# A change to a kernel

A Trainium2 kernel in raw Bass. Each change is traced through the code before it is run; then its result is given, and at the end why.

## The inputs

From the reference program:

~~~python
D_MODEL = 1024
BATCH = 1
SEQ = 256
DEPTH = 2
DEC_BATCH = 8
DEC_SEQ = 4
PAST_LEN = 1024
PAGE_SIZE = 128
HEAD_DIM = 64
MIX_W = D_MODEL
N_HEADS = MIX_W // HEAD_DIM
GLA_HEADS = N_HEADS // 4
GM_HEADS = N_HEADS // 4
SB_HEADS = N_HEADS - GLA_HEADS - GM_HEADS
GLA_W = GLA_HEADS * HEAD_DIM
GM_W = GM_HEADS * HEAD_DIM
SB_W = SB_HEADS * HEAD_DIM
GLA_LOWRANK = 16
GLA_TAU = 16.0
GLA_CHUNK = 64
GM_CHUNK = 128
SB_BLOCK = 128
SB_BIAS_INIT = -6.0
D_FF = ((8 * D_MODEL // 3 + 127) // 128) * 128
N_COND = 9
MACARON_W = 0.5
EPS = 1e-6
IN_COLS = 4 * GLA_W + GLA_LOWRANK + 2 * GM_W + 3 * SB_W
kernel_name = "hymba_gla_gmlp_stickbreak_macaron_decode"
_drawn_inputs = setup_inputs
def setup_inputs(seed: int = 0) -> dict:
    key = jax.random.key(seed)
    ks = jax.random.split(key, 26)
    f32 = jnp.float32
    nrm = lambda k, shape, s: jax.random.normal(k, shape, f32) * s
    n_pages = PAST_LEN // PAGE_SIZE
    n_used = DEC_BATCH * n_pages
    n_pool = n_used + max(1, n_used // 4)
    perm = jax.random.permutation(ks[0], n_pool)
    page_table = perm[:n_used].reshape(DEC_BATCH, n_pages).astype(jnp.int32)
    return {
        "x_prompt": nrm(ks[1], (BATCH, SEQ, D_MODEL), 1.0),
        "x_sample": nrm(ks[2], (DEC_BATCH, DEC_SEQ, D_MODEL), 1.0),
        "c_prompt": nrm(ks[3], (BATCH, D_MODEL), 1.0),
        "c_sample": nrm(ks[4], (DEC_BATCH, D_MODEL), 1.0),
        "cache_sb_k": nrm(ks[5], (DEPTH, n_pool, PAGE_SIZE, SB_HEADS, HEAD_DIM), 1.0),
        "cache_sb_v": nrm(ks[6], (DEPTH, n_pool, PAGE_SIZE, SB_HEADS, HEAD_DIM), 1.0),
        "state_gla": nrm(ks[7], (DEPTH, DEC_BATCH, GLA_HEADS, HEAD_DIM, HEAD_DIM), 1.0),
        "page_table": page_table,
        "cond_w": nrm(ks[8], (DEPTH, D_MODEL, N_COND * D_MODEL), 0.5 * D_MODEL ** -0.5),
        "cond_b": nrm(ks[9], (DEPTH, N_COND * D_MODEL), 0.02),
        "norm_pre": 1.0 + nrm(ks[10], (DEPTH, 3, D_MODEL), 0.05),
        "norm_post": 1.0 + nrm(ks[11], (DEPTH, 3, D_MODEL), 0.05),
        "ffn_w_in": nrm(ks[12], (DEPTH, 2, D_MODEL, 2 * D_FF), D_MODEL ** -0.5),
        "ffn_w_out": nrm(ks[13], (DEPTH, 2, D_FF, D_MODEL), D_FF ** -0.5),
        "mix_w_in": nrm(ks[14], (DEPTH, D_MODEL, IN_COLS), D_MODEL ** -0.5),
        "mix_w_out": nrm(ks[15], (DEPTH, MIX_W, D_MODEL), MIX_W ** -0.5),
        "gla_w_gate2": nrm(ks[16], (DEPTH, GLA_LOWRANK, GLA_W), GLA_LOWRANK ** -0.5),
        "gla_b_gate": nrm(ks[17], (DEPTH, GLA_W), 0.1),
        "gla_norm": 1.0 + nrm(ks[18], (DEPTH, GLA_W), 0.05),
        "gm_ln_w": 1.0 + nrm(ks[19], (DEPTH, GM_W), 0.05),
        "gm_ln_b": nrm(ks[20], (DEPTH, GM_W), 0.02),
        "gm_ws": nrm(ks[21], (DEPTH, GM_HEADS, GM_CHUNK, GM_CHUNK), GM_CHUNK ** -0.5),
        "gm_bs": 1.0 + nrm(ks[22], (DEPTH, GM_HEADS, GM_CHUNK), 0.1),
        "sb_bias": SB_BIAS_INIT + nrm(ks[23], (DEPTH, SB_HEADS), 0.5),
    }
def setup_inputs(seed=0):
    import zlib
    import numpy as np
    out = dict(_drawn_inputs(seed))
    spreads = {}
    factors = {'gla_norm': 17.945,
     'gm_ln_b': 2.938,
     'sb_bias': 38.304,
     'cache_sb_k': 8.0,
     'cache_sb_v': 8.0,
     'gm_bs': 4.346}
    for name, (base, spread) in spreads.items():
        noise = np.random.default_rng([zlib.crc32(name.encode()), seed]).standard_normal(out[name].shape)
        drawn = base * np.exp(spread * noise) if base else spread * noise
        out[name] = __import__('jax').numpy.asarray(drawn.astype(out[name].dtype))
    for name, factor in factors.items():
        out[name] = (out[name] * factor).astype(out[name].dtype)
    return out
~~~

## The kernel

This version passes the check below. Parts that the changes do not touch are left out, as marked.

~~~python
from contextlib import ExitStack
import numpy as np
import concourse.bass as bass
from concourse import mybir
F32 = mybir.dt.float32
F32R = mybir.dt.float32r
I32 = mybir.dt.int32
ALU = mybir.AluOpType
ACT = mybir.ActivationFunctionType
ds = bass.ds
P = 128
EPS = 1e-6
# ... lines 13 to 17 left out
    def __init__(self, sem, per_layer, start=0):
        self.sem, self.per_layer, self.start = sem, per_layer, start
    def at(self, layer, k):
        return layer * self.per_layer + (self.start + k)
def decoder_step(nc, x_prompt, x_sample, c_prompt, c_sample, cache_sb_k, cache_sb_v, state_gla,
# ... lines 23 to 26 left out
    L, NPOOL, PAGE, SBH, HD = cache_sb_k.shape
    D = x_prompt.shape[2]
# ... lines 29 to 31 left out
    T = NP + NS
    KB = D // P
    KP = KB // 2
    FF = ffn_w_out.shape[2]
    FB = FF // P
# ... lines 37 to 39 left out
    GW = GH * HD
    SBW = SBH * HD
    LR = gla_w_gate2.shape[1]
# ... lines 43 to 47 left out
    GP = GH // 2
# ... lines 49 to 51 left out
    assert (L, D, NP, NS, FB, NPG, PAGE, PR, GP, PT_) == (2, 1024, 256, 32, 22, 8, 128, 4, 2, 2)
    GQ, GK, GV, GG, MU, MV, SK, SQ, SV = 0, 2, 4, 6, 8, 10, 12, 16, 20
    NF = 24
    LRC = 4 * GW
    N_IN, N_OUT, N_MI, N_MO = FB, 2 * KB, NF // 2, KB // 2
    POS_IN = [0, N_IN + N_OUT + N_MI + N_MO]
    POS_OUT = [N_IN, POS_IN[1] + N_IN]
    POS_MI = N_IN + N_OUT
    POS_MO = POS_MI + N_MI
    NW = POS_OUT[1] + N_OUT
    NCH = 3 * D // 256
    NPC = B * NPG // 4
    DP_C = [2 * NCH + 2 * NPC, 0, NCH]
    DP_K = 2 * NCH
    DP_V = DP_K + NPC
    ND = 3 * NCH + 2 * NPC
    NC0 = 2 * NCH // 3
    YB_OUT = [0, KB + 2 + N_MO + 2]
    YB_MO = KB + 2
    ctx = ExitStack()
    with ctx:
# ... lines 73 to 79 left out
        at = [BASE]
        def tile(name, shape, dt=F32, offset=None):
            words = int(np.prod(shape[1:]))
            here = at[0] if offset is None else offset
            t = nc.alloc_sbuf_tensor_at(name, shape, dt, offset=here)
            if offset is None:
                at[0] += -(-words * 4 // 32) * 32
            assert here + words * 4 <= TOP, (name, here, words)
            return t
# ... lines 89 to 102 left out
        vec = tile("vec", [P, P])
# ... lines 104 to 118 left out
        w2 = tile("w2", [LR, GW])
# ... lines 120 to 124 left out
        lr = tile("lr", [LR, T])
        eps = tile("eps", [P, 1])
        shared = at[0]
        h_hi = tile("h_hi", [P, FB, T], F32R, shared)
        h_lo = tile("h_lo", [P, FB, T], F32R, shared + FB * T * 4)
        sg = tile("sg", [P, 2, T], F32, shared + 2 * FB * T * 4)
        hf = tile("hf", [P, 2, T], F32, shared + 2 * FB * T * 4 + 2 * T * 4)
        ysq = tile("ysq", [P, 4, T], F32, shared + 2 * FB * T * 4)
        crow = tile("crow", [P, NCH // 2 * P], F32, shared + (2 * FB + 4) * T * 4)
        row_query = tile("row_query", [NS, SG, PR, 4, 2, TS], F32, shared + (2 * FB + 4) * T * 4 + NCH // 2 * P * 4)
        xsq = tile("xsq", [P, KB, T], F32, shared)
        xtok = tile("xtok", [P, 3, D], F32, shared)
        ctok = tile("ctok", [NC, D], F32, shared + 3 * D * 4)
        vrow = tile("vrow", [P, L, P], F32, shared + 4 * D * 4)
        at[0] = shared
# ... lines 140 to 142 left out
        g0 = at[0]
# ... lines 144 to 147 left out
        att = tile("att", [P, PT_, GP, 2, P])
        att_s = tile("att_s", [NS, GP, 2, NS])
        S = tile("S", [P, 2, GP, P])
# ... lines 151 to 158 stand in the diff
        sn = tile("sn", [P, SG, NKEY])
        a_rows = tile("a_rows", [P, NKEY])
# ... lines 161 to 164 left out
        at[0] = a_region
# ... lines 166 to 185 left out
        direct_used = signal("direct_used", ND, 4 + NC0)
# ... lines 187 to 195 left out
        cond_copied = signal("cond_copied", 3 * NCH // 2, 2 + NC0 // 2)
        cond_t = signal("cond_t", 3, 1)
        mod_ready = signal("mod_ready", 3, 1)
        gu_free = signal("gu_free", 2 * (N_IN + 2))
        silu_done = signal("silu_done", 2 * N_IN)
        h_ready = signal("h_ready", 2 * N_IN)
        yb_free = signal("yb_free", 2 * (KB + 2) + (N_MO + 2))
# ... lines 203 to 212 left out
        mix_evac = signal("mix_evac", N_MI + 2)
# ... lines 214 to 298 left out
        def _(sp):
            def weights(l, pos, j, slot, parts):
                sp.wait_ge(lo_done.sem, lo_done.at(l, 2 * pos - 2) + 2 * j)
                for h, src in enumerate(parts):
                    n = src.shape[1] * src.shape[2]
                    dst = raw[:, slot, 1024 * h:1024 * h + n].rearrange("p (k c) -> p k c", c=P)
                    sp.dma_start(dst, src).then_inc(raw_in[slot][h].sem, 16)
            def ffn_in(l, n, j, slot, source=None):
                source = l if source is None else source
                cols = [ffn_w_in[source, n, :, ds(j * P + h * FF, P)] if not isinstance(j, int)
                        else ffn_w_in[source, n, :, j * P + h * FF:j * P + h * FF + P] for h in (0, 1)]
                weights(l, POS_IN[n], j, slot, [c.rearrange("(k p) c -> p k c", p=P) for c in cols])
            def ffn_out(l, n, m, part, slot, q):
                rows = [(11 * part, 6), (11 * part + 6, 5)]
                weights(l, POS_OUT[n], q, slot, [
                    ffn_w_out[l, n, r * P:(r + k) * P, ds(m * P, P)].rearrange("(k p) c -> p k c", p=P)
                    for r, k in rows])
            def mix(l, w, pos, j, slot, col):
                weights(l, pos, j, slot, [w[l, :, ds(col + h * P, P)].rearrange("(k p) c -> p k c", p=P)
                                          for h in (0, 1)])
            def room(l, dp, c):
                sp.wait_ge(direct_used.sem, direct_used.at(l, dp - 3) + c)
            def cond_load(lc, col, slot):
                for k in range(4):
                    r0 = (slot % 2) * (D // 2) + k * P
                    src = cond_w[lc, r0:r0 + P, ds(col + (slot // 2) * 512, 512)]
                    sp.dma_start(direct[:, slot, 512 * k:512 * k + 512], src).then_inc(direct_in[slot].sem, 16)
            def cond(l, i, c, slot):
# ... lines 327 to 333 stand in the diff
            def page_loop(l, cache, dp):
                with sp.Fori(0, NPC // 4) as i:
                    for q in range(4):
                        _, found = nc.values_load_multi_w_load_instructions(
                            pages[0:1, ds(i * 16 + 4 * q, 4)], engines=[sp.engine], min_val=0,
                            max_val=NPOOL - 1,
                            skip_runtime_bounds_check_because="the table holds the pool's page numbers")
                        room(l, dp, i * 4 + q)
                        for t, page in enumerate(found):
# ... lines 343 to 372 stand in the diff
            for layer in range(L):
                for r, n, src in ((V_CB, 72, cond_b[layer].rearrange("(r p) -> r p", p=P)),
# ... lines 375 to 380 left out
                    sp.dma_start(vrow[r:r + n, layer, :], src).then_inc(rows_in.sem, 16)
            for i in range(PT_):
                sp.dma_start(xtok[:, i, :], x_prompt[0, i * P:i * P + P, :]).then_inc(rows_in.sem, 16)
            sp.dma_start(xtok[0:NS, 2, :], x_sample.rearrange("b t d -> (b t) d")).then_inc(rows_in.sem, 16)
            for s in range(2):
                ffn_in(0, 0, s, s)
            with sp.Fori(0, NC0 // 4) as i:
                for s in range(4):
                    sp.wait_ge(direct_used.sem, i * 4 + s + 1)
# ... lines 390 to 402 stand in the diff
                page_loop(l, cache_sb_v, DP_V)
                for s in range(2):
# ... lines 405 to 411 stand in the diff
            for i in range(PT_):
                sp.dma_start(y_prompt[0, i * P:i * P + P, :], xtok[:, i, :]).then_inc(y_out.sem, 16)
            sp.dma_start(y_sample.rearrange("b t d -> (b t) d"), xtok[0:NS, 2, :]).then_inc(y_out.sem, 16)
            sp.wait_ge(y_out.sem, 48)
        @block.tensor
        def _(pe):
# ... lines 418 to 427 left out
            def cond_chunk(l, x, dp, c, slot):
                k = direct_in[slot]
                pair, half = divmod(slot, 2)
                if l is None:
                    pe.wait_ge(k.sem, c * 64 + 64)
                else:
                    pe.wait_ge(k.sem, k.at(l, dp // 4 + 1) * 64 + c * 64)
                if half == 0:
                    if l is None:
                        pe.wait_ge(cond_copied.sem, c * 2 + pair + 1)
                    else:
                        pe.wait_ge(cond_copied.sem, cond_copied.at(l, 6 * x - 1 + pair) + c * 2)
                for kb in range(4):
                    for g in range(4):
                        last = pe.matmul(PS[32 * g:32 * g + 32, 6 + pair, 0:P],
                                         cT[:, 4 * half + kb, :],
                                         direct[:, slot, kb * 512 + g * P:kb * 512 + g * P + P],
                                         start=half == 0 and kb == 0, stop=half == 1 and kb == 3)
                last.then_inc(direct_used.sem, 1)
            def cond_turn(first=0):
                for q in range(first, NCH // 2):
                    last = pe.transpose(cond_sums[:, q * P:q * P + P], crow[:, q * P:q * P + P], ident[:, :])
                last.then_inc(cond_t.sem, 1)
# ... lines 451 to 462 left out
            def first_step(l, n, i):
                pos = POS_IN[n]
                pe.wait_ge(lo_done.sem, lo_done.at(l, 2 * pos + 2) + 8 * i)
                pe.wait_ge(gu_free.sem, gu_free.at(l, n * (N_IN + 2) + 1) + 4 * i)
                paired_products(0, (0, 2), lambda k: pe.wait_ge(a_ready.sem, a_ready.at(l, 2 * n * KP + k + 1)))\
                    .then_inc(w_used.sem, 1)
            def in_step(l, n, j, s):
                pos = POS_IN[n]
                par = s % 2
                for h in range(2):
                    pe.wait_ge(lo_done.sem, lo_done.at(l, 2 * pos + h + 1) + 2 * j)
                    if h == 0:
                        pe.wait_ge(gu_free.sem, gu_free.at(l, n * (N_IN + 2) + 1) + j)
                    last = products(PS[:, 2 * h + par, 0:T], par, 1024 * h, a_hi, a_lo, 0, KB, True, True)
                last.then_inc(w_used.sem, 1)
            def out_chunk(l, n, q, s):
                pos = POS_OUT[n]
                par, part, bank = s % 2, s % 2, (s // 2) % 2
                for h, (k, cnt) in enumerate(((0, 6), (6, 5))):
                    pe.wait_ge(lo_done.sem, lo_done.at(l, 2 * pos + h + 1) + 2 * q)
# ... lines 483 to 498 stand in the diff
                pe.wait_ge(cond_copied.sem, cond_copied.at(l, 6 * cond_in[0] + 6))
                cond_turn()
                with pe.Fori(NCH // 2 + 3, N_IN // 2) as i:
                    for s in range(2):
                        in_step(l, n, i * 2 + s, s)
                yb = YB_OUT[n]
# ... lines 505 to 511 stand in the diff
                        if first and s == 0:
                            pe.wait_ge(h_ready.sem, h_ready.at(l, n * N_IN + 11))
# ... lines 514 to 540 stand in the diff
                        pe.wait_ge(x_sq.sem, x_sq.at(l, seam * KP + k // 2 + 1))
                    last = pe.matmul(PS[:, 4, 0:T], ones[:, :], xsq[:, k, :], start=k == 0, stop=k == KB - 1)
                last.then_inc(ssx_done.sem, 1)
# ... lines 544 to 570 left out
            with pe.Fori(0, NC0 // 4) as i:
                for s in range(4):
                    cond_chunk(None, 0, 0, i, s)
# ... lines 574 to 582 stand in the diff
                            pe.wait_ge(mix_evac.sem, mix_evac.at(l, 1) + 2 * i)
                            last = paired_products(0, (0, 1), lambda k: pe.wait_ge(
                                a_ready.sem, a_ready.at(l, KP + k + 1)))
                        else:
                            for h in range(2):
                                pe.wait_ge(lo_done.sem, lo_done.at(l, 2 * POS_MI + h + 3) + 4 * i)
                                if h == 0:
# ... lines 590 to 595 stand in the diff
                    pe.matmul(PS[:, 7, 0:T], lrw_hi[:, k, :], a_lo[:, k, :], start=False, stop=False)
                    last = pe.matmul(PS[:, 7, 0:T], lrw_lo[:, k, :], a_hi[:, k, :], start=False, stop=k == KB - 1)
                last.then_inc(lr_sum.sem, 1)
                pe.wait_ge(mix_evac.sem, mix_evac.at(l, N_MI + 2))
# ... lines 600 to 624 left out
                with pe.Fori(0, SG) as i:
                    def turn(n):
                        q, t = divmod(n, 4)
# ... lines 628 to 634 left out
                    def score(n):
                        pe.wait_ge(kt_ready.sem, kt_ready.at(l, n + 1) + 4 * NPG * i)
                        smp, page = divmod(n, NPG)
# ... lines 638 to 641 left out
                        if n % 4 == 3:
                            last.then_inc(direct_used.sem, 1)
                    pe.wait_ge(bias_got.sem, bias_got.at(l, 1))
                    turn(0)
                    pe.wait_ge(q_staged.sem, q_staged.at(l, 1) + i)
                    pe.wait_ge(z_free.sem, z_free.at(l, 1) + i)
                    for n in range(4 * NPG):
                        if n + 1 < 4 * NPG:
                            turn(n + 1)
# ... lines 651 to 790 left out
                with pe.Fori(0, SG) as i:
# ... lines 792 to 797 left out
                    for smp in range(4):
                        for q in range(2):
# ... lines 800 to 809 left out
                            last.then_inc(direct_used.sem, 1)
# ... lines 811 to 821 left out
                for j in range(N_MO):
# ... lines 823 to 832 left out
                            last = pe.matmul(PS[:, 5, 0:T], ones[:, :], ysq[:, 2 * ((j - 1) % 2) + h, :], start=j == 1 and h == 0, stop=False)
                pe.wait_ge(yb_free.sem, yb_free.at(l, KB + 2 + 2 + N_MO))
# ... lines 835 to 842 stand in the diff
                sl, n = token_tile(i)
                for k in range(KB):
# ... lines 845 to 848 left out
        def _(act):
            def split(l, pos, i, s, kind="in", only=(0, 1)):
                for h, (at_, n) in enumerate(halves(kind)):
                    if h not in only:
                        continue
                    k = raw_in[s][h]
                    act.wait_ge(k.sem, k.at(l, pos // 2 + 1) * 16 + i * 16)
                    if h == 0:
                        act.wait_ge(w_used.sem, w_used.at(l, pos + s - 1) + 2 * i)
                    act.activation(w_hi[:, s, at_:at_ + n], raw[:, s, at_:at_ + n], ACT.Copy)\
                        .then_inc(hi_done.sem, 1)
            def ffn(l, n, after):
                pos, out = POS_IN[n], POS_OUT[n]
                def silu(j, s):
                    act.wait_ge(w_used.sem, w_used.at(l, pos + 1) + j)
                    act.wait_ge(gu_free.sem, gu_free.at(l, n * (N_IN + 2) + 1) + j)
                    act.activation(sg[:, s, :], PS[:, s, 0:T], ACT.Silu).then_inc(silu_done.sem, 1)
                act.preload_act_table_set(SILU_TABLES)
                with act.Fori(0, N_IN // 2 - 1) as i:
                    for s in range(2):
                        split(l, pos, i + 1, s)
                        silu(i * 2 + s, s)
                for s in range(2):
                    split(l, out, 0, s, "out")
                    silu(N_IN - 2 + s, s)
                act.drain()
                act.sem_inc(yb_free.sem, 2)
                act.preload_act_table_set(LOG_TABLES)
                def evac(m, s):
                    act.wait_ge(w_used.sem, w_used.at(l, out + 2) + 2 * m)
                    act.activation(Y[:, ds(m, 1), :] if not isinstance(m, int) else Y[:, m:m + 1, :],
                                   PS[:, s:s + 1, 0:T], ACT.Copy)
                    act.activation(ysq[:, s, :], PS[:, s, 0:T], ACT.Square).then_inc(yb_free.sem, 1)
                with act.Fori(0, KB // 2 - 1) as i:
                    for g in range(2):
                        for s in range(2):
                            split(l, out, 2 * i + 1 + g, s, "out")
                        evac(2 * i + g, g)
                for s in range(2):
                    split(l, out, KB - 1, s, "out")
                evac(KB - 2, 0)
                split(*after, 0, 0)
                evac(KB - 1, 1)
# ... lines 892 to 895 left out
            def scale_prompt(p, pair):
                for kb in (2 * pair, 2 * pair + 1):
                    last = act.activation(Y[:, kb, 0:NP], X[:, kb, 0:NP], ACT.Copy, scale=M[:, p, KB + kb, 0:1])
                return last
            def seam_post(l, k, after):
                act.wait_ge(ssy_done.sem, ssy_done.at(l, k + 1))
                if k == 0:
                    act.sem_inc(mix_evac.sem, 2)
                rsqrt(rstd[:, 0, :], PS[:, 5, 0:T], 1.0 / D).then_inc(std_y.sem, 1)
                split(*after, 0, 1, only=(0,))
                for j in range(KP):
                    act.wait_ge(x_upd.sem, x_upd.at(l, k * KP + j + 1))
                    act.activation(xsq[:, 2 * j:2 * j + 2, :], X[:, 2 * j:2 * j + 2, :], ACT.Square)\
                        .then_inc(x_sq.sem, 1)
                    last = scale_prompt((k + 1) % 3, j)
                last.then_inc(x_scaled.sem, 1)
                if k == 2:
                    split(*after, 0, 1, only=(1,))
            def pre(l, p, after=None):
                act.wait_ge(ssx_done.sem, ssx_done.at(l, p))
                rsqrt(rstd[:, 1, :], PS[:, 4, 0:T], 1.0 / D).then_inc(std_x.sem, 1)
                if after:
                    split(*after, 0, 1, only=(1,))
# ... lines 919 to 935 left out
            for s in range(2):
                split(0, POS_IN[0], 0, s)
            act.wait_ge(mod_ready.sem, 1)
# ... lines 939 to 941 left out
            with act.Fori(0, L) as l:
                pre(l, 0)
                ffn(l, 0, (l, POS_MI))
                seam_post(l, 0, (l, POS_MI))
                pre(l, 1, (l, POS_MI))
                act.wait_ge(small_in.sem, small_in.at(l, 1) * 64)
                act.wait_ge(zeroed.sem, zeroed.at(l, 1))
                act.activation(lrw_hi[:, :, 0:LR], lr_raw[:, :, :], ACT.Copy).then_inc(lrw_round.sem, 1)
                def mix_read(j, s):
                    act.wait_ge(w_used.sem, w_used.at(l, POS_MI + 1) + j)
                    out = Fm[:, 2 * j:2 * j + 2, :] if isinstance(j, int) else Fm[:, ds(2 * j, 2), :]
                    act.activation(out, PS[:, 2 * s:2 * s + 2, 0:T], ACT.Copy).then_inc(mix_evac.sem, 1)
                with act.Fori(0, N_MI // 2 - 1) as i:
                    for s in range(2):
                        split(l, POS_MI, i + 1, s)
# ... lines 957 to 961 left out
                act.activation(lr[:, :], PS[0:LR, 7, 0:T], ACT.Copy).then_inc(lr_ready.sem, 1)
# ... lines 963 to 1030 left out
                with act.Fori(0, SG) as i:
# ... lines 1032 to 1051 left out
                for j in range(N_MO):
                    if j < 2:
                        split(l, POS_MO, 1, j % 2)
                    elif j == 2:
                        split(l, POS_IN[1], 0, 0)
# ... lines 1057 to 1060 left out
                seam_post(l, 1, (l, POS_IN[1]))
                pre(l, 2, (l, POS_IN[1]))
                ffn(l, 1, (l + 1, POS_IN[0]))
                seam_post(l, 2, (l + 1, POS_IN[0]))
# ... lines 1065 to 1071 left out
        def _(dve):
            tt, ts_, stt, cp = dve.tensor_tensor, dve.tensor_scalar, dve.scalar_tensor_tensor, dve.tensor_copy
            def split(l, pos, i, s, kind="in", only=(0, 1)):
                for h, (at_, n) in enumerate(halves(kind)):
                    if h not in only:
                        continue
                    dve.wait_ge(hi_done.sem, hi_done.at(l, 2 * (pos + s) + h + 1) + 4 * i)
                    tt(w_lo[:, s, at_:at_ + n], raw[:, s, at_:at_ + n], w_hi[:, s, at_:at_ + n],
                       ALU.subtract).then_inc(lo_done.sem, 1)
            def copy_sums(used, i, pair, first=0):
                dve.wait_ge(direct_used.sem, used + 2 * pair + 2 + 4 * i)
                cp(crow[:, ds(i * 2 * P + (first + pair) * P, P)], PS[:, 6 + pair, 0:P]).then_inc(cond_copied.sem, 1)
            def modulation(i, gate, v):
                acc = PS[:, 6:8, :].rearrange("p a (k c) -> p (a k) c", c=32)[:, 0:NF, 0:NC]
                def col(v, a, n):
                    return v(a, n).unsqueeze(2).to_broadcast([P, n, NC])
                m = M[:, i, :, :]
                if gate:
                    g, w = gate
                    mg = M[:, g, 2 * KB:, :]
                    tt(mg, acc[:, 0:KB, :], col(w, V_CB + NF * g + 2 * KB, KB), ALU.add)
                tt(m[:, 0:2 * KB, :], acc[:, KB:NF, :], col(v, V_CB + NF * i, 2 * KB), ALU.add)
                dve.drain()
                if gate:
                    stt(mg, mg, 1.0 if g == 1 else 0.5, col(w, V_POST + KB * g, KB), ALU.mult, ALU.mult)
                stt(m[:, KB:2 * KB, :], m[:, KB:2 * KB, :], 1.0, col(v, V_PRE + KB * i, KB), ALU.add, ALU.mult)\
                    .then_inc(mod_ready.sem, 1)
# ... lines 1099 to 1103 left out
                return row.unsqueeze(1).to_broadcast([P, n, T])
            def gate_prompt(k, kb0, kb1):
                for kb in range(kb0, kb1):
# ... lines 1107 to 1113 stand in the diff
                if k > 0:
                    dve.sem_inc(gu_free.sem, 2)
                gate_prompt(k, gated, KB)
                tt(sample(Y), sample(Y), per_sample(k, 2 * KB), ALU.mult)
                dve.drain()
                dve.wait_ge(std_y.sem, std_y.at(l, k + 1))
                for j in range(KP):
                    y, x = Y[:, 2 * j:2 * j + 2, :], X[:, 2 * j:2 * j + 2, :]
                    tt(y, y, over_blocks(rstd[:, 0, :], 2), ALU.mult)
                    dve.drain()
# ... lines 1124 to 1129 stand in the diff
                dve.wait_ge(x_scaled.sem, x_scaled.at(l, p))
                dve.wait_ge(std_x.sem, std_x.at(l, p + 1))
                def low(j):
# ... lines 1133 to 1148 left out
                if after:
                    split(*after, 0, 1, only=(1,))
            def ffn(l, n, after):
                pos, out = POS_IN[n], POS_OUT[n]
                def hidden(j, s):
                    dve.wait_ge(silu_done.sem, silu_done.at(l, n * N_IN + 1) + j)
                    at_ = slice(j, j + 1) if isinstance(j, int) else ds(j, 1)
                    tt(hf[:, s:s + 1, :], sg[:, s:s + 1, :], PS[:, 2 + s:3 + s, 0:T], ALU.mult)\
                        .then_inc(gu_free.sem, 1)
                    dve.drain()
                    cp(h_hi[:, at_, :], hf[:, s:s + 1, :])
                    dve.drain()
# ... lines 1161 to 1172 stand in the diff
                        hidden(i * 2 + s, s)
                for s in range(2):
                    split(l, out, 0, s, "out")
                    hidden(N_IN - 2 + s, s)
                dve.wait_ge(cond_t.sem, cond_t.at(l, 1 if n == 0 else 3))
                here, following = lambda a, k: vec[:, a:a + k], lambda a, k: vecs[:, L - 1, a:a + k]
                modulation(i_in, (2 * n, here), here if n == 0 else following)
                with dve.Fori(0, KB // 2 - 1) as i:
# ... lines 1181 to 1196 stand in the diff
            dve.sem_inc(cond_copied.sem, 2)
            dve.wait_ge(tposed.sem, 1)
            for i in range(3):
# ... lines 1200 to 1207 left out
            for s in range(2):
                split(0, POS_IN[0], 0, s)
            with dve.Fori(0, NC0 // 4) as i:
                for pair in range(2):
                    copy_sums(4, i, pair, 2)
            dve.wait_ge(cond_t.sem, 1)
            modulation(0, None, lambda a, k: vecs[:, 0, a:a + k])
# ... lines 1215 to 1217 left out
            with dve.Fori(0, L) as l:
                dve.drain()
# ... lines 1220 to 1233 stand in the diff
                dve.wait_ge(zeroed.sem, zeroed.at(l, 1))
                for h in range(2):
# ... lines 1236 to 1249 left out
                for j in range(GP):
                    ts_(gt[0][:, j, :], PS[:, 4 + j, 0:T], vec[:, V_GB + j:V_GB + j + 1], None, ALU.add)
# ... lines 1252 to 1261 left out
                for j in range(GP):
                    last = ts_(dm[:, j, :], dm[:, j, :], vec[:, V_LW + j:V_LW + j + 1],
                               vec[:, V_LB + j:V_LB + j + 1], ALU.mult, ALU.add)
# ... lines 1265 to 1382 left out
                for j in range(GP):
                    last = stt(Y[:, j, :], gt[0][:, j, :], vec[:, V_GN + j:V_GN + j + 1], Fm[:, GG + j, :],
# ... lines 1385 to 1430 left out
                dve.wait_ge(heads_round.sem, heads_round.at(l, 1))
                tt(a_lo[:, :, :], Y[:, :, :], a_hi[:, :, :], ALU.subtract).then_inc(heads_ready.sem, 1)
# ... lines 1433 to 1439 stand in the diff
        @block.gpsimd
        def _(pool):
# ... lines 1442 to 1486 left out
            def after(sig, l, k):
                pool.wait_ge(sig.sem, sig.at(l, k))
                pool.sem_inc(pool_past.sem, 1)
            with pool.Fori(0, L) as l:
                after(ssy_done, l, 1)
                lrc = mix_w_in[l, :, LRC:LRC + LR].rearrange("(k p) c -> p k c", p=P)
# ... lines 1493 to 1496 left out
                pool.memset(lrw_hi[:, :, :].bitcast(F32), 0.0)
                pool.memset(lrw_lo[:, :, :].bitcast(F32), 0.0)
                pool.memset(qz[:, :, :, :], 0.0).then_inc(zeroed.sem, 1)
                after(lr_sum, l, 1)
# ... lines 1501 to 1511 left out
                after(kv_k, l, 3)
                after(kv_v, l, 3)
# ... lines 1514 to 1519 left out
                after(gm_tc, l, 4)
                pool.dma_start(gm_v_sample[l, :, :, :].rearrange("b t d -> (b t) d"), vn[0:NS, 2, :])\
                    .then_inc(gmv_out.sem, 16)
                after(s_ready, l, CPB)
# ... lines 1524 to 1527 left out
                after(s0_new, l, GP)
# ... lines 1529 to 1537 left out
INPUTS = ["x_prompt", "x_sample", "c_prompt", "c_sample", "cache_sb_k", "cache_sb_v", "state_gla",
          "page_table", "cond_w", "cond_b", "norm_pre", "norm_post", "ffn_w_in", "ffn_w_out",
          "mix_w_in", "mix_w_out", "gla_w_gate2", "gla_b_gate", "gla_norm", "gm_ln_w", "gm_ln_b",
# ... lines 1541 to 1561 left out
~~~

## The check

Each version is built for the chip and then run in the instruction-level simulator with its race detector on. The run must end, and the outputs must be finite and agree with the reference within bounds. A version can fail by a data race, a semaphore race, a deadlock, NaN or inf, wrong values, a read of memory that it has not written, or a refusal by the build. The simulator fills memory that was never written with NaN and refuses most reads of bytes that still belong to an earlier tile.

## Change 1, to the kernel above

~~~diff
--- before.py
+++ after.py
@@ -151,8 +151,8 @@
         S0 = tile("S0", [P, B, GP, HD])
         lr_raw = tile("lr_raw", [P, KB, LR], F32, g0 + 4 * 4 * GP * T - 4 * GP * T)
         assert at[0] <= TOP, at[0] - TOP
-        lrw_hi = tile("lrw_hi", [P, KB, P], F32R, g0 + 4 * 4 * GP * T)
-        lrw_lo = tile("lrw_lo", [P, KB, P], F32R, g0 + 4 * 4 * GP * T + KB * P * 4)
+        lrw_hi = tile("lrw_hi", [P, KB, P], F32R, shared + (2 * FB + 4) * T * 4 + NCH // 2 * P * 4)
+        lrw_lo = tile("lrw_lo", [P, KB, P], F32R, shared + (2 * FB + 4) * T * 4 + NCH // 2 * P * 4 + KB * P * 4)
         z = tile("z", [P, SG, NKEY], F32, shared + SQ * T * 4)
         at[0] = g0
         sm = tile("sm", [P, SG, NKEY])
@@ -327,7 +327,7 @@
                 room(l, DP_C[i], c * 4 + slot)
                 if i:
                     cond_load(l, i * 3 * D - D + c * D, slot)
-                elif isinstance(c, int):
+                elif c == 0:
                     cond_load(l, 8 * D, slot)
                 else:
                     cond_load(L - 1, c * D - D, slot)
@@ -343,30 +343,26 @@
                             src = cache[l, ds(page, 1), :, :, :].rearrange("o s h d -> s (o h d)")
                             sp.dma_start(direct[:, q, 512 * t:512 * t + 512], src)\
                                 .then_inc(direct_in[q].sem, 16)
-            def ffn(l, n, conds_in, conds_out):
-                if n:
+            def ffn(l, n):
+                if n == 0:
+                    with sp.Fori(0, NCH // 4) as i:
+                        for s in range(4):
+                            ffn_in(l, n, i * 4 + (s + 2), s % 2)
+                            cond(l, 1, i, s)
+                else:
                     for s in range(4):
                         ffn_in(l, n, s + 2, s % 2)
-                        cond(*conds_in, 0, s)
-                with sp.Fori(n, NCH // 4) as i:
-                    for s in range(4):
-                        ffn_in(l, n, i * 4 + (s + 2), s % 2)
-                        cond(*conds_in, i, s)
-                with sp.Fori(NCH // 2 + 1, N_IN // 2) as i:
+                        cond(l, 0, 2, s)
+                with sp.Fori(NCH // 2 + 1 if n == 0 else 3, N_IN // 2) as i:
                     for s in range(2):
                         ffn_in(l, n, i * 2 + s, s)
-                if conds_out:
-                    with sp.Fori(0, NCH // 4) as i:
-                        for s in range(4):
-                            ffn_out(l, n, i * 2 + s // 2, s % 2, s % 2, i * 4 + s)
-                            cond(*conds_out, i, s)
-                    with sp.Fori(NCH // 4, N_OUT // 4) as i:
-                        for s in range(4):
-                            ffn_out(l, n, i * 2 + s // 2, s % 2, s % 2, i * 4 + s)
-                else:
-                    with sp.Fori(0, N_OUT // 4) as i:
-                        for s in range(4):
-                            ffn_out(l, n, i * 2 + s // 2, s % 2, s % 2, i * 4 + s)
+                with sp.Fori(0, N_OUT // 4) as i:
+                    for s in range(4):
+                        ffn_out(l, n, i * 2 + s // 2, s % 2, s % 2, i * 4 + s)
+            def cond_seam(l, i):
+                for c in range(2):
+                    for s in range(4):
+                        cond(l, i, c, s)
             sp.dma_start(pages[:, :], page_table.rearrange("b n -> (b n)").unsqueeze(0)).then_inc(rows_in.sem, 16)
             sp.dma_start(ctok[0:1, :], c_prompt).then_inc(rows_in.sem, 16)
             sp.dma_start(ctok[1:NC, :], c_sample).then_inc(rows_in.sem, 16)
@@ -390,13 +386,14 @@
                     cond_load(0, i * D, s)
             sp.wait_ge(rows_in.sem, ROWS * 16)
             with sp.Fori(0, L) as l:
-                ffn(l, 0, (l, 1), (l, 2))
-                with sp.Fori(0, LRC // 512) as i:
+                ffn(l, 0)
+                for i, c in ((0, 0), (1, 1), (2, 2), (3, 4), (4, 3), (5, 5)):
                     for s in range(2):
-                        mix(l, mix_w_in, POS_MI, i * 2 + s, s, i * 512 + s * 256)
-                for i, c in ((2, 2), (3, 4), (4, 3), (5, 5)):
-                    for s in range(2):
-                        mix(l, mix_w_in, POS_MI, i * 2 + s, s, c * 512 + s * 256 + LR)
+                        mix(l, mix_w_in, POS_MI, i * 2 + s, s, c * 512 + s * 256 + (LR if i > 1 else 0))
+                        if i in (1, 2):
+                            cond(l, 2, 2, 2 * (i - 1) + s)
+                    if i == 0:
+                        cond_seam(l, 2)
                 for s in range(2):
                     mix(l, mix_w_out, POS_MO, s, s, s * 256)
                 page_loop(l, cache_sb_k, DP_K)
@@ -405,7 +402,8 @@
                     mix(l, mix_w_out, POS_MO, 2 + s, s, (2 + s) * 256)
                 for s in range(2):
                     ffn_in(l, 1, s, s)
-                ffn(l, 1, (l, 0), None)
+                cond_seam(l, 0)
+                ffn(l, 1)
                 for s in range(2):
                     ffn_in(l + 1, 0, s, s, source=L - 1)
             sp.wait_ge(out_copied.sem, 1)
@@ -483,16 +481,27 @@
                     last = products(PS[:, bank, 0:T], par, 1024 * h, h_hi, h_lo, 11 * part + k, cnt,
                                     part == 0 and h == 0, part == 1 and h == 1)
                 last.then_inc(w_used.sem, 1)
-            def ffn(l, n, cond_in, cond_out):
-                with pe.Fori(0, NCH // 4) as i:
+            def ffn(l, n, cond_in):
+                def steps(i, chunk):
                     for s in range(4):
                         if s == 0:
                             first_step(l, n, i)
                         else:
                             in_step(l, n, i * 4 + s, s)
-                        if s == 0:
-                            pe.wait_ge(mod_ready.sem, mod_ready.at(l, cond_in[0]))
-                        cond_chunk(l, *cond_in, i, s)
+                        chunk(i, s)
+                def all_chunks(i, s):
+                    if s == 0:
+                        pe.wait_ge(mod_ready.sem, mod_ready.at(l, cond_in[0]))
+                    cond_chunk(l, *cond_in, i, s)
+                def last_chunks(i, s):
+                    if i * 4 + s < 5:
+                        cond_chunk(l, *cond_in, *divmod(7 + i * 4 + s, 4))
+                if n == 0:
+                    with pe.Fori(0, NCH // 4) as i:
+                        steps(i, all_chunks)
+                else:
+                    for i in range(NCH // 4):
+                        steps(i, last_chunks)
                 with pe.Fori(NCH // 2, NCH // 2 + 3) as i:
                     for s in range(2):
                         in_step(l, n, i * 2 + s, s)
@@ -505,7 +514,7 @@
                 def squares(m, s, begins=False, ends=False):
                     pe.wait_ge(yb_free.sem, yb_free.at(l, yb + 3) + m)
                     return pe.matmul(PS[:, 5, 0:T], ones[:, :], ysq[:, s, :], start=begins, stop=ends)
-                def group(i, with_cond, first=False, turn=False):
+                def group(i, first=False):
                     for s in range(4):
                         if s % 2 == 0:
                             pe.wait_ge(yb_free.sem, yb_free.at(l, yb + 1 + s // 2) + i * 2)
@@ -514,27 +523,23 @@
                         if first and s == 1:
                             pe.wait_ge(h_ready.sem, h_ready.at(l, (n + 1) * N_IN))
                         out_chunk(l, n, i * 4 + s, s)
-                        if with_cond:
-                            if s == 0:
-                                pe.wait_ge(mod_ready.sem, mod_ready.at(l, cond_out[0]))
-                            cond_chunk(l, *cond_out, i, s)
-                        if s == 1 and turn:
-                            pe.wait_ge(cond_copied.sem, cond_copied.at(l, 6 * cond_out[0] + 6))
-                            cond_turn()
                         if s == 1 and not first:
                             squares(i * 2 - 1, 1)
                         if s == 3:
                             squares(i * 2, 0, begins=first)
                 NG = N_OUT // 4
-                group(0, bool(cond_out), True)
-                if cond_out:
-                    with pe.Fori(1, NG - 1) as i:
-                        group(i, True)
-                else:
-                    with pe.Fori(1, NG - 1) as i:
-                        group(i, False)
-                group(NG - 1, False, turn=bool(cond_out))
+                group(0, True)
+                with pe.Fori(1, NG - 1) as i:
+                    group(i)
+                group(NG - 1)
                 squares(2 * NG - 1, 1, ends=True).then_inc(ssy_done.sem, 1)
+            def filled_seam(l, seam, x, dp):
+                pe.wait_ge(mod_ready.sem, mod_ready.at(l, x))
+                for s in range(4):
+                    cond_chunk(l, x, dp, 0, s)
+                seam_squares(l, seam)
+                for s in range(3):
+                    cond_chunk(l, x, dp, 1, s)
             def seam_squares(l, seam):
                 for k in range(KB):
                     if k % 2 == 0:
@@ -574,9 +579,9 @@
             pe.wait_ge(cond_copied.sem, 2 + NC0 // 2)
             cond_turn(2)
             with pe.Fori(0, L) as l:
-                ffn(l, 0, (0, DP_C[1]), (1, DP_C[2]))
-                seam_squares(l, 0)
-                with pe.Fori(0, N_MI // 2) as i:
+                ffn(l, 0, (0, DP_C[1]))
+                filled_seam(l, 0, 1, DP_C[2])
+                def mix_steps(i):
                     for s in range(2):
                         if s == 0:
                             pe.wait_ge(lo_done.sem, lo_done.at(l, 2 * POS_MI + 2) + 4 * i)
@@ -590,6 +595,16 @@
                                     pe.wait_ge(mix_evac.sem, mix_evac.at(l, 2) + 2 * i)
                                 last = products(PS[:, 2 + h, 0:T], 1, 1024 * h, a_hi, a_lo, 0, KB, True, True)
                         last.then_inc(w_used.sem, 1)
+                        if isinstance(i, int) and i * 2 + s < 5:
+                            cond_chunk(l, 1, DP_C[2], *divmod(7 + i * 2 + s, 4))
+                for i in range(3):
+                    mix_steps(i)
+                with pe.Fori(3, N_MI // 2 - 1) as i:
+                    mix_steps(i)
+                pe.wait_ge(cond_copied.sem, cond_copied.at(l, 12))
+                cond_turn()
+                mix_steps(N_MI // 2 - 1)
+                pe.wait_ge(mod_ready.sem, mod_ready.at(l, 2))
                 pe.wait_ge(lrw_ready.sem, lrw_ready.at(l, 1))
                 for k in range(KB):
                     pe.matmul(PS[:, 7, 0:T], lrw_hi[:, k, :], a_hi[:, k, :], start=k == 0, stop=False)
@@ -835,8 +850,8 @@
                 for h in range(2):
                     last = pe.matmul(PS[:, 5, 0:T], ones[:, :], ysq[:, 2 * ((N_MO - 1) % 2) + h, :], start=False, stop=h == 1)
                 last.then_inc(ssy_done.sem, 1)
-                seam_squares(l, 1)
-                ffn(l, 1, (2, DP_C[0]), None)
+                filled_seam(l, 1, 2, DP_C[0])
+                ffn(l, 1, (2, DP_C[0]))
                 seam_squares(l, 2)
             pe.wait_ge(x_upd.sem, x_upd.at(L, 0))
             for i in range(3):
@@ -1107,7 +1122,7 @@
                     ts_(Y[:, kb, 0:NP], Y[:, kb, 0:NP], M[:, k, 2 * KB + kb, 0:1], None, ALU.mult)
             def scale_samples(p):
                 tt(sample(Y), sample(X), per_sample(p, KB), ALU.mult)
-            def seam_post(l, k, yb, gated, after):
+            def seam_post(l, k, yb, gated, after, group=None):
                 dve.wait_ge(yb_free.sem, yb_free.at(l, yb))
                 if k == 1:
                     dve.wait_ge(outs_done.sem, outs_done.at(l, 1))
@@ -1124,6 +1139,9 @@
                     tt(x, x, y, ALU.add).then_inc(x_upd.sem, 1)
                 dve.drain()
                 scale_samples((k + 1) % 3)
+                if group is not None:
+                    for pair in range(2):
+                        copy_sums(direct_used.at(l, DP_C[group]), 0, pair)
                 split(*after, 0, 1, only=(0,) if k < 2 else (0, 1))
             def pre(l, p, after=None):
                 dve.drain()
@@ -1161,12 +1179,24 @@
                     tt(h_lo[:, at_, :], hf[:, s:s + 1, :], h_hi[:, at_, :], ALU.subtract)\
                         .then_inc(h_ready.sem, 1)
                 i_in = 1 if n == 0 else 0
-                with dve.Fori(0, NCH // 4) as i:
-                    for s in range(4):
-                        split(l, pos, i * 2 + (s // 2 + 1), s % 2)
-                        hidden(i * 4 + s, s % 2)
-                        if s >= 2:
-                            copy_sums(direct_used.at(l, DP_C[i_in]), i, s - 2)
+                if n == 0:
+                    with dve.Fori(0, NCH // 4) as i:
+                        for s in range(4):
+                            split(l, pos, i * 2 + (s // 2 + 1), s % 2)
+                            hidden(i * 4 + s, s % 2)
+                            if s >= 2:
+                                copy_sums(direct_used.at(l, DP_C[i_in]), i, s - 2)
+                else:
+                    copy_sums(direct_used.at(l, DP_C[i_in]), 1, 0)
+                    for j in range(6):
+                        split(l, pos, j // 2 + 1, j % 2)
+                        hidden(j, j % 2)
+                        if j in (0, 3, 5):
+                            copy_sums(direct_used.at(l, DP_C[i_in]), 1 if j == 0 else 2, 0 if j == 3 else 1)
+                    with dve.Fori(3, NCH // 2) as i:
+                        for s in range(2):
+                            split(l, pos, i + 1, s)
+                            hidden(i * 2 + s, s)
                 with dve.Fori(NCH // 2, N_IN // 2 - 1) as i:
                     for s in range(2):
                         split(l, pos, i + 1, s)
@@ -1181,16 +1211,11 @@
                     for g in range(2):
                         for s in range(2):
                             split(l, out, 2 * i + 1 + g, s, "out")
-                        if n == 0:
-                            copy_sums(direct_used.at(l, DP_C[2]), i, g)
                 for s in range(2):
                     split(l, out, KB - 1, s, "out")
                 dve.wait_ge(yb_free.sem, yb_free.at(l, YB_OUT[n] + 2 + KB - 2))
                 gate_prompt(2 * n, 0, KB - 2)
                 split(*after, 0, 0)
-                if n == 0:
-                    dve.wait_ge(cond_t.sem, cond_t.at(l, 2))
-                    modulation(2, (1, here), here)
             dve.sem_inc(lo_done.sem, 4)
             dve.sem_inc(w_used.sem, 2)
             dve.sem_inc(direct_used.sem, 4)
@@ -1220,14 +1245,22 @@
                 cp(vec[:, :].unsqueeze(1), vecs[:, ds(l, 1), :])
                 pre(l, 0)
                 ffn(l, 0, (l, POS_MI))
-                seam_post(l, 0, YB_OUT[0] + 2 + KB, KB - 2, (l, POS_MI))
+                seam_post(l, 0, YB_OUT[0] + 2 + KB, KB - 2, (l, POS_MI), 2)
                 pre(l, 1, (l, POS_MI))
                 dve.wait_ge(lrw_round.sem, lrw_round.at(l, 1))
                 tt(lrw_lo[:, :, 0:LR], lr_raw[:, :, :], lrw_hi[:, :, 0:LR], ALU.subtract)\
                     .then_inc(lrw_ready.sem, 1)
-                with dve.Fori(0, N_MI // 2 - 1) as i:
+                copy_sums(direct_used.at(l, DP_C[2]), 1, 0)
+                for j in range(6):
+                    split(l, POS_MI, j // 2 + 1, j % 2)
+                    if j in (0, 3, 5):
+                        copy_sums(direct_used.at(l, DP_C[2]), 1 if j == 0 else 2, 0 if j == 3 else 1)
+                with dve.Fori(3, N_MI // 2 - 1) as i:
                     for s in range(2):
                         split(l, POS_MI, i + 1, s)
+                dve.wait_ge(cond_t.sem, cond_t.at(l, 2))
+                own = lambda a, k: vec[:, a:a + k]
+                modulation(2, (1, own), own)
                 for s in range(2):
                     split(l, POS_MO, 0, s)
                 dve.wait_ge(mix_evac.sem, mix_evac.at(l, N_MI + 2))
@@ -1433,7 +1466,7 @@
                 for s in range(2):
                     split(l, POS_MO, 1, s)
                 split(l, POS_IN[1], 0, 0)
-                seam_post(l, 1, YB_MO + 2 + N_MO, 0, (l, POS_IN[1]))
+                seam_post(l, 1, YB_MO + 2 + N_MO, 0, (l, POS_IN[1]), 0)
                 pre(l, 2, (l, POS_IN[1]))
                 ffn(l, 1, (l + 1, POS_IN[0]))
                 seam_post(l, 2, YB_OUT[1] + 2 + KB, KB - 2, (l + 1, POS_IN[0]))
~~~

### Trace

1. Diff by hunk.
- Tiles: `lrw_hi`/`lrw_lo` move to `shared + (2*FB+4)*T*4 + NCH//2*P*4`.
- SP: `cond` tests `c == 0`; `ffn` drops `conds_out`; `cond_seam` is added; group 2 loads move to seam 0 and mix, group 0 loads to seam 1 and ffn 1 (`direct`, `direct_in`, `direct_used`).
- PE: `steps`, `last_chunks`, `filled_seam`, `mix_steps`; cond products in banks 6 and 7 at new times; the second `cond_turn` moves into mix.
- DVE: `copy_sums` in `seam_post`, ffn 1 and mix (`crow`, `cond_copied`); `modulation(2, ...)` moves from ffn 0 to the end of the mix splits.

2. Constants: T=288, FB=22, KB=8, NCH=12, NC0=8, NPC=16, DP_C=[56,0,12], ND=68, N_IN=22, N_OUT=16, N_MI=12. `cond_copied` has 18 per layer, start 6.

3. SP columns. For i=0, c=0 gives `8*D` of layer l; c=1 and 2 give 0 and D of layer L-1, as before. `cond(l, i, c, slot)` in `cond_seam` covers c=0,1, and the later calls cover c=2, slots 0..3 (`2*(i-1)+s` = 0,1,2,3). Order over the layer is still group 1, group 2, K, V, group 0, so `k.at(l, dp//4+1)*64 + c*64` still counts correctly. Columns in mix: i=0,1 without LR, the others with it. Same as the old two loops.

4. Ffn loads. n=0: indices 2..13, then 14..21. n=1: 2..5, then `Fori(3, 11)` gives 6..21. None is skipped or repeated. Output q is 0..15 once each.

5. Does seam 0 deadlock? SP loads mix 0 and 1 (waiting for the lo splits of the last two output pieces, which DVE issues before the seam), then chunks 0..7. Chunk 7 waits for chunk 3 to be used. PE in `filled_seam` waits `mod_ready.at(l, 1)`, incremented by DVE in ffn 0, and runs chunks 0..3 before the squares. DVE's two `copy_sums` wait for +2 and +4 past the group base. Those are met before `seam_squares`. Then the x squares, chunks 4, 5, 6: chunk 4 waits `at(l, 5) + 2`, copy (0,0); chunk 6 waits copy (0,1). Both copies precede DVE's split and `pre`. No cycle.

6. Mix order. SP: load 2, chunk 8, load 3, chunk 9, load 4, chunk 10, load 5, chunk 11. PE: step 0, chunk 7, step 1, chunk 8, step 2, chunk 9, step 3, chunk 10, step 4, chunk 11 (`divmod(7 + j, 4)`). DVE: copy (1,0), split 2, copy (1,1), splits 3, 4, 5, copy (2,0), splits 6, 7, copy (2,1).
- Copy (1,0) needs six chunks: met in the seam.
- Copy (1,1) needs eight: chunk 7 follows step 0, whose weights were split before.
- Load 4 needs split 2, load 5 split 3. Split 3 follows copy (1,1), hence step 0 and chunk 7, and needs ACT's hi part, which waits for step 1.
- Copy (2,0) needs chunk 9, after step 2; weights 2 are split already.
- Chunk 8 waits copy (1,0), chunk 10 waits copy (1,1). Both come earlier on DVE.
- Split 7 needs ACT's hi part, which waits for step 5; step 5 needs split 5 and no later split. Copy (2,1) needs chunk 11, after step 4.
No circular wait appears.

7. End of mix. PE runs steps 6..9, waits `cond_copied.at(l, 12)`, turns, then runs steps 10 and 11. DVE splits 8..11 before waiting `cond_t.at(l, 2)`. Splits 10 and 11 need steps 8 and 9, which stand before the turn. DVE then runs `modulation`, and PE waits `mod_ready.at(l, 2)` before `PS[:, 7, 0:T]` is overwritten by the low-rank product. That closes the bank 7 question, because the PSUM reads precede a drain and the increment.

8. Did modulation 2 move past a reader? It writes `M[:, 1, 2*KB:]` and `M[:, 2, 0:2*KB]`. Seam 0 uses gate 0 and the scale half of group 1. Gate 1 is read in seam 1, and group 2's scale after x_upd of seam 1. ACT's `scale_prompt` waits `x_upd`, which DVE raises later than the modulation. `own` reads `vec`, copied at layer start. Values match the old call.

9. Seam 1 and ffn 1. `filled_seam(l, 1, 2, DP_C[0])` waits `mod_ready.at(l, 2)`; chunk 0 waits for group 2's copy (2,0), `at(l, 11)`. Its loads follow `ffn_in` 0 and 1, which need the splits of w_out pieces 2 and 3; DVE makes these before `seam_post`. In ffn 1 DVE copies (1,0), splits 2, `hidden(0)`, copies (1,1) after chunk 7; copy (2,0) comes after `hidden(3)` and (2,1) after `hidden(5)`, when chunks 9 and 11 are ahead on PE. Splits go 2..7, 8..13, 14..21; hidden goes 0..5, 6..11, 12..19, and 20, 21 in the tail. `cond_turn` waits `at(l, 18)`: 6+6+6 copies. `cond_t` counts 1, 2, 3 in the right order.

10. Bank collisions. The Trainium skill's PSUM page makes any two engines on one bank and quadrant at once an error. Copy of pair 0 reads bank 6 while PE writes bank 7; PE returns to bank 6 only after `cond_copied`. Mix uses banks 0..3, the sums 4 and 5. Clear.

11. Is `crow` still being read when overwritten? Group 2's first copy follows DVE's own wait on `cond_t.at(l, 1)`, group 0's follows `at(l, 2)`, and the transposes read `crow` before that increment. In seam 1 state and token output DMAs could read overlapping bytes; `dve.wait_ge(outs_done.sem, outs_done.at(l, 1))` stands at the head of `seam_post` for k=1, ahead of the copies.

12. Do `crow` and the moved tiles clash in mix? From `shared`: h ends at 50688, ysq at 55296, crow at 58368; `lrw_hi` is 58368..62464, `lrw_lo` to 66560. They miss crow, ysq and `Fm` entries written in mix (24*1152 = 27648 bytes if first in the region). They share bytes with `row_query`, which PE reads only before the layer loop; the pool memset follows `after(ssy_done, l, 1)`, and lrw is last read before `lr_sum`, ahead of attention. `zeroed` and `lrw_round` still order memset, ACT and DVE.

13. The position of g0, `qz`, `lr_raw` relative to crow, and TOP rest on lines left out. Whether `lr_raw` (g0+6912, 512 bytes) or `qz` touches crow, and whether `shared`+66560 fits, cannot be totalled. S0 loads also sit in left-out pool lines; if issued after `lr_sum`, the turn is already past on PE.

14. Removed block: the output loop of ffn 0 loses its chunk waits and copies together, and `h_ready` and `yb_free` waits stay. The counts that later depended on them are rechecked above.

15. No fault follows from the printed lines. The riskiest access is the longer-lived `crow` beside the moved `lrw` tiles; `outs_done`, `cond_copied.at(l, 12)` and `lr_sum` order what can be seen. The forecast is that the version passes, with residual risk in the unseen layout.

Verdict before the run: it passes the check (chance of passing: 77 in 100).

### Result

The version passed the check. It also gave the right result on a Trainium2 chip.

## Why change 1 passed

A near version failed with a data race:

~~~text
RaceCondition: Single-core race (core 0)
WRITE(crow_88) without proper synchronization with prior op WRITE(lrw_hi_109) which is Pool instruction #54, but this WRITE is only synchronized with Pool instructions through #49.
Prior Instruction I-9839 :  PL Memset out=[dt.float32@lrw_hi_109_set:[[1024, 128], [1, 1024]]] mode=Const constant=0 
Current Instruction I-8813 : DVE TensorCopy wait:S[direct_used]>=R[DVE_tmp_8810] out=[dt.float32@crow_88_set:[[768, 128], [1, 128]]] in=[dt.float32@PS_set+3072:[[4096, 128], [1, 128]]]  update:S[cond_copied]++1
~~~

From that version to this one:

~~~diff
--- before.py
+++ after.py
@@ -152,6 +152,6 @@
         lr_raw = tile("lr_raw", [P, KB, LR], F32, g0 + 4 * 4 * GP * T - 4 * GP * T)
         assert at[0] <= TOP, at[0] - TOP
-        lrw_hi = tile("lrw_hi", [P, KB, P], F32R, g0 + 4 * 4 * GP * T)
-        lrw_lo = tile("lrw_lo", [P, KB, P], F32R, g0 + 4 * 4 * GP * T + KB * P * 4)
+        lrw_hi = tile("lrw_hi", [P, KB, P], F32R, shared + (2 * FB + 4) * T * 4 + NCH // 2 * P * 4)
+        lrw_lo = tile("lrw_lo", [P, KB, P], F32R, shared + (2 * FB + 4) * T * 4 + NCH // 2 * P * 4 + KB * P * 4)
         z = tile("z", [P, SG, NKEY], F32, shared + SQ * T * 4)
         at[0] = g0
~~~

The place most likely to break is `crow` against the memset of `lrw_hi`. From `shared`, `crow` fills bytes 55296 to 58368. The new offset starts `lrw_hi` at 58368 (to 62464) and `lrw_lo` ends at 66560, so they touch but do not overlap.

Pool issues `pool.memset(lrw_hi...)` once `after(ssy_done, l, 1)` passes. The new `copy_sums(direct_used.at(l, DP_C[group]), 0, pair)` in `seam_post` also writes `crow` around then. DVE learns of the memset only later, through `lrw_round` (ACT waits for `zeroed` first).

The near version kept `g0 + 4 * 4 * GP * T`. Its message pairs Pool's memset of `lrw_hi` with a DVE copy from `PS+3072` (bank 6, pair 0) into the start of `crow`, ordered with Pool only through #49, not #54. The seam 0 copy is the likely one: later copies follow `lrw_round`. The race shows that the old range overlapped `crow`; the position of `g0` is not printed.

In the kernel before change 1 the group 2 copies and their `cond_turn()` came in ffn 0, before the `ssy_done` increment on which the memset waits. The deciding rule, that overlapping writes on two engines need a wait, comes from the message and from the Trainium skill's page "Trainium Architecture — The Big Picture", which says that engines run in parallel and that unsynchronised access to the same memory is a hazard.

The trace in hindsight. The forecast was right. Step 12 decided it: it put `crow` at 55296 to 58368 and `lrw_hi` at 58368, and the sums recount correctly. Step 15 named the right neighbours, but credited `outs_done`, `cond_copied` and `lr_sum`; against the memset in seam 0, the disjoint offset is what protects. The trace did not say why the tiles had moved. Step 13 rested on left-out lines: the accepted build settles the fit under `TOP`, and the clean run shows no clash of `lr_raw` or `qz` with `crow` in the simulator. The chip result was right as well.

To carry over. When writes to a scratch buffer move past the signal that lets another engine fill an aliased tile, compute both byte ranges; if they overlap, move one tile to other bytes, or order all uses of the one, reads included, before the other is filled.
